# A change to a kernel

A Trainium2 kernel in raw Bass. Each change is traced through the code before it is run; then its result is given, and at the end why.

## The inputs

From the reference program:

~~~python
D_MODEL = 1024
BATCH = 1
SEQ = 256
DEPTH = 1
D_MIX = D_MODEL
HG_WIDTH = D_MIX // 2
HG_DK = 128
HG_DV = 128
HG_HEADS = HG_WIDTH // HG_DV
HG_CHUNK = 64
NSA_WIDTH = D_MIX - HG_WIDTH
NSA_DH = 64
NSA_HEADS = NSA_WIDTH // NSA_DH
NSA_KV_HEADS = 2
NSA_GROUP = NSA_HEADS // NSA_KV_HEADS
CMP_LEN = 32
CMP_STRIDE = 16
SLC_LEN = 64
SLC_TOPK = 16
WIN = 512
Q_BLOCK = 128
PLE_DIM = 256
PEER_HEADS = 8
PEER_NKEYS = 128
PEER_N = PEER_NKEYS * PEER_NKEYS
PEER_DKEY = 256
PEER_TOPK = 16
PEER_TOKEN_BLOCK = 128
EPS = 1e-6
KV_WIDTH = NSA_KV_HEADS * NSA_DH
SPLIT_SIZES = (HG_WIDTH, HG_WIDTH, HG_WIDTH, HG_WIDTH, NSA_WIDTH,
               KV_WIDTH, KV_WIDTH, KV_WIDTH, KV_WIDTH, KV_WIDTH, KV_WIDTH, 3 * NSA_HEADS)
SPLIT_POINTS = tuple(int(v) for v in np.cumsum(SPLIT_SIZES)[:-1])
D_IN = int(sum(SPLIT_SIZES))
DEPTH_2 = 2
SB_HEADS = 8
SB_HEAD_DIM = 64
SB_WIDTH = SB_HEADS * SB_HEAD_DIM
RET_HEADS = 4
RET_HEAD_DIM = 128
RET_WIDTH = RET_HEADS * RET_HEAD_DIM
def setup_inputs(seed=0):
    out = dict(first_inputs(seed))
    for name, value in second_inputs(seed + 1).items():
        if name != "x":
            out[name + "_2"] = value
    return out
def setup_inputs(seed=0):
    import zlib
    import numpy as np
    out = dict(_drawn_inputs(seed))
    spreads = {}
    factors = {'hg_lb_logits': 4.315,
     'hg_out_norm': 3.004,
     'nsa_q_norm': 2.741,
     'nsa_k_norm': 2.976,
     'ple_gate_norm': 8.0,
     'sb_q_gain_2': 8.0,
     'sb_k_gain_2': 8.0,
     'ret_out_gain_2': 7.243,
     'gla_b_alpha_2': 3.708,
     'gla_out_gain_2': 7.808,
     'ffn_norm_g_2': 3.412,
     'ffn_conv_b_2': 8.0}
    for name, (base, spread) in spreads.items():
        noise = np.random.default_rng([zlib.crc32(name.encode()), seed]).standard_normal(out[name].shape)
        drawn = base * np.exp(spread * noise) if base else spread * noise
        out[name] = __import__('jax').numpy.asarray(drawn.astype(out[name].dtype))
    for name, factor in factors.items():
        out[name] = (out[name] * factor).astype(out[name].dtype)
    return out
~~~

## The kernel

This version passes the check below. Parts that the changes do not touch are left out, as marked.

~~~python
from contextlib import ExitStack
import numpy as np
import concourse.bass as bass
from concourse import mybir
F32 = mybir.dt.float32
U32 = mybir.dt.uint32
F32R = mybir.dt.float32r
I32 = mybir.dt.int32
ALU = mybir.AluOpType
ACT = mybir.ActivationFunctionType
X = mybir.AxisListType.X
P = 128
T, D = 256, 1024
TT, KD = T // P, D // P
EPS = 1e-6
BIG = 1e30
CH = 64
# ... lines 18 to 21 left out
NH, NG, DH = 8, 2, 64
CMP_LEN, CMP_STRIDE = 32, 16
NCMP = (T - CMP_LEN) // CMP_STRIDE + 1
PH, NK, TOPK = 8, 128, 16
PAIRS = PH * TOPK
# ... lines 27 to 32 stand in the diff
def v_on_pe(u, b):
    return u < UNITS - 1 or b % 2 == 0
def pe_rows_before(u, b):
    return u * UROWS + (b if u < UNITS - 1 else (b + 1) // 2)
def vec_rows_before(u, b):
    return u * UROWS + b - pe_rows_before(u, b)
# ... lines 39 to 46 left out
G_MIX, G_LB, FIRST_ROWS = 0, 8, 16
G_OUT1, G_PLE, G_MIX2, G_FFN2, G_OUT2, G_OUT3 = 16, 24, (32, 40), (48, 56), 64, 72
G_SBQ, G_SBK, G_NQ, G_KC, G_KS, G_KW, G_BAL, G_COLS = 80, 81, 82, 83, 84, 85, 86, 90
G_ROWS, G_ONE = G_COLS - FIRST_ROWS, G_OUT2
CW_ROWS = 4 * FT
C_COLS = {}
# ... lines 53 to 61 left out
def shape_constants():
# ... lines 63 to 87 left out
    hn = np.arange(NH * NCMP)
# ... lines 89 to 101 left out
CHUNK_AT = {}
for _i, (_n, _c) in enumerate(CHUNKS):
    CHUNK_AT.setdefault(_n, _i)
OWN = 2
# ... lines 106 to 112 stand in the diff
            used = [used[0] + 1, used[1] + 1]
        else:
            plan.append((turn, tuple(used)))
            used[turn] += 1
# ... lines 117 to 128 stand in the diff
        def sb(name, shape, dt=F32):
            return ctx.enter_context(nc.sbuf_tensor(name, shape, dt))
        def sem(name):
            return ctx.enter_context(nc.semaphore(name))
        h = sb("h", [P, TT, D])
        hn = sb("hn", [P, TT, D])
        xT = sb("xT", [P, KD, T])
        with ExitStack() as outside_ffn:
            mixed, proj, arena, k2tok, state, wX = (outside_ffn.enter_context(nc.sbuf_tensor(*t, F32)) for t in (
# ... lines 138 to 149 left out
        ring = sb("ring", [P, RING, 4096])
# ... lines 151 to 153 left out
        gcol = sb("gcol", [P, 96])
        cw = sb("cw", [P, 2, CW_ROWS])
        pe_col = sb("pe_col", [P, 2, CMP_LEN])
        w2 = sb("w2", [DH, 2, DH])
        walpha = sb("walpha", [16, 512])
        gaT = sb("gaT", [16, T])
# ... lines 160 to 166 stand in the diff
        kvc = sb("kvc", [NCMP, 4, DH])
        kcd = sb("kcd", [NCMP, NG, 2, DH])
        kcT = sb("kcT", [P, NG, NCMP])
# ... lines 170 to 173 left out
        gates = sb("gates", [P, TT, 24])
# ... lines 175 to 178 left out
        ps = ctx.enter_context(nc.psum_tensor("ps", [P, 8, 512], F32))
        psf = ps[:].rearrange("p b n -> p (b n)")
        ident = cst[:, slice(*C_COLS["ident"])]
        def cview(name):
            return cst[:, slice(*C_COLS[name])]
        def block(i, n=1):
            return arena[:, i:i + n, :].rearrange("p a n -> p (a n)")
        def grid(ap, b, c):
            return ap.rearrange("p (b c) -> p b c", b=b, c=c)
        def tokens(lo, n, tt=None):
            v = proj[:].rearrange("p (t n) -> p t n", t=TT)
# ... lines 190 to 196 stand in the diff
        p_raw, pT = grid(proj[:, 6144:6656], TT, T), grid(proj[:, 6656:7168], 2, T)
        rows = mixed[:].rearrange("p a n -> p (a n)")
        g_rows, cw_rows, pe_rows = rows[:, 0:P], grid(rows[:, P:3 * P], 2, P), grid(rows[:, 3 * P:5 * P], 2, P)
        first_rows = rows[0:FIRST_ROWS, 5 * P:6 * P]
        w1 = wX[:].rearrange("p (k l m) -> p k l m", k=2, l=CMP_LEN)
        keys_raw, keysT = grid(wX[:, 0:2048], 16, P), grid(wX[:, 2048:4096], 16, P)
        ple = grid(wX[:, 0:2048], TT, D)
        xT_rows = xT[:].rearrange("p (t a) n -> p t (a n)", t=TT)
        v_slots = [mixed[:, 0, :], mixed[:, 1, :], xT_rows[:, 0, :], xT_rows[:, 1, :],
# ... lines 206 to 208 left out
        diags = [state[:, 2, P * j:P * (j + 1)] for j in range(DIAGS)]
        gain_in, ident_in, consts_in, first_in, rows_blank, rows_in, w1_in, small_in, keys_in, p_in = map(sem, (
            "gain_in", "ident_in", "consts_in", "first_in", "rows_blank", "rows_in", "w1_in", "small_in", "keys_in", "p_in"))
        x_in = [sem(f"x_in{tt}") for tt in range(TT)]
        chunk_loaded = [sem(f"chunk_loaded{i}") for i in range(RING)]
        chunk_done = sem("chunk_done")
# ... lines 215 to 220 stand in the diff
        lb_in, lb_exp = sem("lb_in"), sem("lb_exp")
        sig_ready = sem("sig_ready")
        cl_forget, cl_log, cl_diff, cl_exp, cl_ready = map(sem, ("cl_forget", "cl_log", "cl_diff", "cl_exp", "cl_ready"))
        cl_a_done, cl_a_ready, cl_k2_turned, cl_k2_ready = map(sem, (
            "cl_a_done", "cl_a_ready", "cl_k2_turned", "cl_k2_ready"))
        cl_add_done, cl_state_ready, cl_o_done, cl_o_read = map(sem, (
            "cl_add_done", "cl_state_ready", "cl_o_done", "cl_o_read"))
        qk_ready, qk_turned, qk_read = map(sem, ("qk_ready", "qk_turned", "qk_read"))
        blk_ready, hid_done, hid_ready, kvc_done, kvc_ready = map(sem, (
            "blk_ready", "hid_done", "hid_ready", "kvc_done", "kvc_ready"))
        kcd_ready, kc_turned, kcT_ready, vb_done, vb_ready = map(sem, (
            "kcd_ready", "kc_turned", "kcT_ready", "vb_done", "vb_ready"))
        cs_done, cs_shift, cs_exp, pc_ready, pc_turned, pcT_ready, oc_done = map(sem, (
            "cs_done", "cs_shift", "cs_exp", "pc_ready", "pc_turned", "pcT_ready", "oc_done"))
        s_done, s_shift, s_exp, p_turned, pT_ready, pv_done, o_read = map(sem, (
            "s_done", "s_shift", "s_exp", "p_turned", "pT_ready", "pv_done", "o_read"))
        keys_turned, keysT_ready, sk_done, sk_read, ple_turned, pleT_ready = map(sem, (
# ... lines 238 to 241 left out
        u_used, v_pe_used, v_dve_used, diag_ready, slots_taken, units_taken = map(sem, (
# ... lines 243 to 257 left out
        def unit_scores(u):
            return proj[:, 2048 + 512 * u:2048 + 512 * (u + 1)]
# ... lines 260 to 263 left out
        def product_slot(i):
            name, c = CHUNKS[i]
            n = chunk_width(name, c)
            return slot(i)[:, 0:KD * n].rearrange("p (k n) -> p k n", k=KD)
# ... lines 268 to 274 left out
        def read_out(i):
            turn_, used = PLAN[i]
            return pair_read[turn_], used[turn_] + 1
        def unit_free(j):
            before, k = unit_weights(j - 2)[0], (j - 2) % FUNITS
            if k < 2 * FCH and k % 2 == 0:
# ... lines 281 to 288 stand in the diff
        blockctx = ctx.enter_context(nc.Block())
        @blockctx.sync
        def _(sp):
            for tt in range(TT):
                sp.dma_start(h[:, tt, :], a["x"][0, tt * P:(tt + 1) * P, :]).then_inc(x_in[tt], 16)
            for i, (name, c) in enumerate(CHUNKS):
                if i >= RING:
                    sp.wait_ge(chunk_done, i - RING + 1)
                if name == "ple_proj":
                    dst, src = slot(i)[:, 0:2048].rearrange("p (k n) -> p k n", k=2), a["ple_proj"][0].rearrange("(k p) n -> p k n", p=P)
                    sp.dma_start(dst, src).then_inc(chunk_loaded[i % RING], 16)
                elif name.startswith("up"):
                    dst = slot(i).rearrange("p (u k n) -> p u k n", u=2, k=KD)
                    sp.dma_start(dst, weights[name][:, :, :, 256 * c:256 * c + 256].rearrange("p k u n -> p u k n")).then_inc(chunk_loaded[i % RING], 16)
                elif name.startswith("down"):
                    dst = slot(i)[:, 0:2048].rearrange("p (k n) -> p k n", k=2)
                    sp.dma_start(dst, weights[name][:, 2 * c:2 * c + 2, :]).then_inc(chunk_loaded[i % RING], 16)
                else:
                    n = chunk_width(name, c)
                    sp.dma_start(product_slot(i), weights[name][:, :, 512 * c:512 * c + n]).then_inc(chunk_loaded[i % RING], 16)
# ... lines 309 to 312 left out
        def _(pe):
            mm = nc.tensor.matmul
            def turn(name):
# ... lines 316 to 323 stand in the diff
                            last = nc.tensor.transpose(ps[:, 4 + b, (k % 2) * T + tt * P:(k % 2) * T + (tt + 1) * P],
                                                       src[:, tt, k * P:(k + 1) * P], ident)
# ... lines 326 to 331 stand in the diff
            def x_ready(k):
                if turned and k % 2 == 0:
# ... lines 334 to 336 left out
            def begin(i):
                turn_, used = PLAN[i]
                pe.wait_ge(chunk_loaded[i % RING], 16 * (i // RING + 1))
                for side in (0, 1):
                    if turn_ in (None, side) and used[side]:
                        pe.wait_ge(pair_read[side], used[side])
# ... lines 343 to 350 left out
            def by_features(i, tiles, m=P):
                w = product_slot(i)
                for j in range(tiles):
                    o = psf[0:m, 1024 * PLAN[i][0] + T * j:][:, 0:T]
                    for k in range(KD):
                        x_ready(k)
                        last = mm(o, w[:, k, j * P:j * P + m], xT[:, k, :], start=(k == 0), stop=(k == KD - 1))
                return last
            def chunk_products(n, q1, k1, k2):
                pe.wait_ge(cl_ready, n + 1)
                for hd in range(HH):
                    for tt in range(TT):
                        for cc in range(2):
                            at = slice(tt * P + cc * CH, tt * P + cc * CH + CH)
# ... lines 365 to 480 left out
            def scores(u):
                tt, hd = u // NH, u % NH
                nk = (tt + 1) * P
# ... lines 484 to 515 left out
            pe.wait_ge(pcT_ready, 1)
            pe.wait_ge(vb_ready, 1)
            pe.wait_ge(cl_o_read, 1)
# ... lines 519 to 562 stand in the diff
            for tt in range(TT):
                for k in range(2):
                    last = nc.tensor.transpose(ps[:, 0, k * T + tt * P:k * T + (tt + 1) * P], p_raw[:, tt, k * P:(k + 1) * P], ident)
# ... lines 566 to 573 left out
            last.then_inc(chunk_done, 1)
            pe.wait_ge(sk_read, UNITS)
            for u in range(UNITS):
                for b in range(UROWS):
                    if v_on_pe(u, b):
                        n = pe_rows_before(u, b)
# ... lines 580 to 587 stand in the diff
            turn("ple")
            plain_product("ple_gate_w", 2)
            filler(4, 6)
            turn("mix2a")
            i1 = CHUNK_AT["even_w_in"]
            for c in range(3):
                begin(i1 + c)
                by_tokens(i1 + c, 0, 512, 0).then_inc(chunk_done, 1)
# ... lines 596 to 599 left out
            def sticks(u):
                at = slice(DH * (u % 2), DH * (u % 2) + DH)
# ... lines 602 to 759 left out
        def _(act):
            do = nc.scalar.activation
            def squares(name):
                n = NORMS.index(name)
                if name != "mix1":
                    do(std[0:1, ROOTS.index(name), 31:32], ident[0:1, 0:1], ACT.Sqrt)
                parts = [(0, tt, slice(0, D)) for tt in range(TT)]
                if name in BY_CHUNK:
                    parts = [(c, tt, slice(512 * c, 512 * c + 512)) for c in range(2) for tt in range(TT)]
                for part, tt, at in parts:
                    if name == "mix1":
                        act.wait_ge(x_in[tt], 16)
                    elif name == "ple":
                        act.wait_ge(h_ready, tt + 1)
                    elif name == "mix2a":
                        act.wait_ge(h_ready, TT + part + 1)
                    elif name == "mix2b":
                        act.wait_ge(down_read, tt + 1)
                    else:
                        act.wait_ge(*read_out(CHUNK_AT[BY_CHUNK[name]] + part))
                    last = do(hn[:, tt, at], h[:, tt, at], ACT.Square, scale=D ** -0.5, accum_out=ss[:, n, part, tt:tt + 1])
                last.then_inc(ss_ready, 1)
# ... lines 782 to 785 left out
            def root(name, w, p=P):
                k = ROOTS.index(name)
                act.wait_ge(var_ready, k + 1)
                do(std[0:p, k, 0:w], var[0:p, k, 0:w], ACT.Sqrt).then_inc(std_ready, 1)
            def turn(name):
                n, g = TURNS.index(name), TURN_GAIN[name]
                for b in (1, 3):
                    act.wait_ge(turn_done, 4 * n + b + 1)
                    for k in (2 * b, 2 * b + 1):
                        col = G_ONE if g is None else g + k
                        last = do((x_hi if name.startswith("ffn") else xT)[:, k, :], ps[:, 4 + b, (k % 2) * T:(k % 2 + 1) * T], ACT.Copy,
                                  scale=gcol[:, col:col + 1])
                    last.then_inc(xT_act, 1)
# ... lines 799 to 853 left out
            for b, g in enumerate((G_NQ, G_NQ, G_KS, G_KW)):
                act.wait_ge(qk_turned, b + 1)
                dst = block(2)[:, 512 * b:512 * b + 512] if b < 2 else block(6)[:, 512 * (b - 2):512 * (b - 1)]
                do(dst, ps[:, 4 + b, :], ACT.Copy, scale=gcol[:, g:g + 1]).then_inc(qk_read, 1)
# ... lines 858 to 864 left out
            def exps(u):
                tt, hd = u // NH, u % NH
                nk = (tt + 1) * P
                act.wait_ge(s_shift, u + 1)
                for kind in range(2):
# ... lines 870 to 898 stand in the diff
            for side in (0, 1):
                do(ple[:, side, :], pair(side), ACT.Copy).then_inc(pair_read[side], 1)
# ... lines 901 to 905 left out
            for u in range(UNITS):
                part = slice(u * UROWS, (u + 1) * UROWS)
                act.wait_ge(u_used, ROOM + UROWS * (u + 1))
# ... lines 909 to 1040 left out
        def _(dve):
            v = nc.vector
            links = [0]
            def link(ins):
                links[0] += 1
                ins.then_inc(dve_chain, 1)
                dve.wait_ge(dve_chain, links[0])
            def rsqrt(name, src, w, p=P, width=None):
# ... lines 1049 to 1055 left out
                    ins = v.tensor_scalar(var[0:p, k, 0:w], src, 1.0 / width, EPS, ALU.mult, ALU.add)
                ins.then_inc(var_ready, 1)
                dve.wait_ge(std_ready, k + 1)
# ... lines 1059 to 1075 stand in the diff
                    dve.wait_ge(turn_done, 4 * n + b + 1)
                    for k in (2 * b, 2 * b + 1):
                        col = G_ONE if g is None else g + k
                        ins = v.tensor_scalar((x_hi if name.startswith("ffn") else xT)[:, k, :], ps[:, 4 + b, (k % 2) * T:(k % 2 + 1) * T],
                                              gcol[:, col:col + 1], None, ALU.mult)
                    ins.then_inc(xT_dve, 1)
            def residual(name, first_unit=None):
                i1 = CHUNK_AT[name]
                for c in range(2):
                    if c and first_unit is not None:
                        split(first_unit)
                        split(first_unit + 1)
                    dve.wait_ge(chunk_done, i1 + c + 1)
                    o = h[:, :, 512 * c:512 * (c + 1)]
                    v.tensor_tensor(o, o, pair(PLAN[i1 + c][0]).rearrange("p (t n) -> p t n", t=TT), ALU.add)\
                        .then_inc(pair_read[PLAN[i1 + c][0]], 1)
# ... lines 1092 to 1095 left out
            def over(ap, shape):
                return ap.unsqueeze(len(shape) - 1).broadcast_to(shape)
# ... lines 1098 to 1135 left out
            def heads_rms(name, x, sq, n, w):
                link(v.tensor_tensor(sq, x, x, ALU.mult))
                k = ROOTS.index(name)
                link(v.tensor_reduce(std[:, k, 0:n], grid(sq, n, w), X, ALU.add))
                return rsqrt(name, std[:, k, 0:n], n, width=w)
# ... lines 1141 to 1256 left out
            v.tensor_tensor(pc3, pc3, over(cst8[:, 2, :], (P, TT * NH, NCMP)), ALU.mult).then_inc(pc_ready, 1)
            dve.wait_ge(pc_turned, 1)
            v.tensor_copy(pcT.rearrange("p t n -> p (t n)"), ps[0:NH * NCMP, 1, 0:T]).then_inc(pcT_ready, 1)
            def shift(u):
                tt, hd = u // NH, u % NH
                nk = (tt + 1) * P
                dve.wait_ge(s_done, u + 1)
                s_ = grid(block(0, 2)[:, (u % 4) * 512:(u % 4 + 1) * 512], 2, T)[:, :, 0:nk]
# ... lines 1265 to 1273 stand in the diff
                link(v.reciprocal(coef[:, tt, 0:2, :], sums[:, tt]))
                link(v.tensor_tensor(coef[:, tt, 0:2, :], coef[:, tt, 0:2, :], g3[:, 1:3, :], ALU.mult))
# ... lines 1276 to 1302 stand in the diff
            place, pick = (small[:, 256 + 64 * j:320 + 64 * j] for j in range(2))
            halves = [small[:, 384 + UROWS * j:384 + UROWS * (j + 1)] for j in range(3)]
            st = state[:].rearrange("p c n -> p (c n)")
            cand, rest, onehot = st[:, 0:512], st[:, 512:1024], st[:, 1024:2048]
            def best16(src, left, vals, idx, n):
# ... lines 1308 to 1315 left out
                    ins = v.max(vals[:, j, 8:16], left[:, j, :])
                link(ins)
                for j in range(n):
# ... lines 1319 to 1325 stand in the diff
                link(v.tensor_tensor(grid(grid(cand, HPAIR, TOPK * TOPK)[:, hd, :], TOPK, TOPK), over(top_v[:, 2 * hd, :], (P, TOPK, TOPK)),
                                     top_v[:, 2 * hd + 1, :].unsqueeze(1).broadcast_to((P, TOPK, TOPK)), ALU.add))
            def best_sums(hd):
# ... lines 1329 to 1343 left out
            def route(u):
# ... lines 1345 to 1349 left out
                v.tensor_copy(routes[:, u * UROWS:(u + 1) * UROWS], halves[2]).then_inc(idx_ready, 1)
            def products(u, lo, n):
# ... lines 1352 to 1358 stand in the diff
                w3 = grid(w_, HPAIR, TOPK)
                total, share = (small[:, 480 + HPAIR * j:480 + HPAIR * (j + 1)] for j in range(2))
# ... lines 1361 to 1365 left out
                v.tensor_tensor(w_, w_, dots[:, u * UROWS:(u + 1) * UROWS], ALU.mult).then_inc(weights_ready, 1)
                dve.wait_ge(weights_ready, u + 1)
            def weighted_row(u, b):
                n = vec_rows_before(u, b)
# ... lines 1370 to 1378 stand in the diff
                        products(u + 1, b, 1)
                    if not v_on_pe(u, b):
                        weighted_row(u, b)
            for hd in range(HPAIR):
                best_keys(0, hd)
            for hd in range(HPAIR):
# ... lines 1385 to 1395 stand in the diff
            for u in range(UNITS):
                more = u + 2 < UNITS
                if more:
# ... lines 1399 to 1404 stand in the diff
                if more:
                    best_sums(0)
# ... lines 1407 to 1411 left out
                    places(u + 2)
                both_rows(u, 22, 5)
# ... lines 1414 to 1425 stand in the diff
            i1 = CHUNK_AT["ple_gate_w"]
            for c in range(2):
                dve.wait_ge(*read_out(i1 + c))
                g_ = grid(proj[:, c * 1024:(c + 1) * 1024], TT, 512)
                link(v.tensor_tensor(g_, g_, ple[:, :, 512 * c:512 * (c + 1)], ALU.mult))
                v.tensor_tensor(h[:, :, 512 * c:512 * (c + 1)], h[:, :, 512 * c:512 * (c + 1)], g_, ALU.add).then_inc(h_ready, 1)
# ... lines 1432 to 1434 left out
            dve.wait_ge(*read_out(i1))
            dve.wait_ge(*read_out(i1 + 1))
# ... lines 1437 to 1446 left out
            def rope(tt, kind):
                dve.wait_ge(*read_out(i1 + 3 + kind))
                shape = (P, HH, 64)
                at = slice(HH * kind * P, HH * (kind + 1) * P)
# ... lines 1451 to 1581 left out
            for half_ in range(2):
                dve.wait_ge(*read_out(i1 + 5 + half_))
                at = slice(512 * half_, 512 * half_ + 512)
# ... lines 1585 to 1590 left out
        def _(pool):
# ... lines 1592 to 1618 left out
            for half_ in range(2):
                for kind in range(2):
                    pool.dma_start(w1[DH * half_:DH * half_ + DH, kind], a["cmp_w1"][0, kind].rearrange("(l d) m -> d l m", d=DH)).then_inc(w1_in, 16)
            pool.dma_start(w2[:], a["cmp_w2"][0].rearrange("k d m -> d k m")).then_inc(small_in, 16)
# ... lines 1623 to 1630 stand in the diff
                pool.wait_ge(pool_chain, steps + 1)
            def gather_u(u, b):
                pool.wait_ge(u_used, u * UROWS + (b + 1))
                pool.sem_inc(slots_taken, 1)
                pool.indirect_dma_start(arena[:, b % GATHER_SLOTS, :], None, a["peer_u"][0],
                                        bass.IndirectOffsetOnAxis(ap=stage[:, b // TOPK, b % TOPK:b % TOPK + 1], axis=0))\
                    .then_inc(u_landed[b % GATHER_SLOTS], 16)
            def gather_v(u, b, last=False):
                s_ = b % GATHER_SLOTS
                if not last or b < GATHER_SLOTS:
                    pool.wait_ge(v_pe_used, u * UROWS + (b + 1))
                elif v_on_pe(u, b):
                    pool.wait_ge(v_pe_used, ROOM + pe_rows_before(u, b - GATHER_SLOTS) + 1)
# ... lines 1644 to 1685 left out
~~~

## The check

Each version is built for the chip and then run in the instruction-level simulator with its race detector on. The run must end, and the outputs must be finite and agree with the reference within bounds. A version can fail by a data race, a semaphore race, a deadlock, NaN or inf, wrong values, a read of memory that it has not written, or a refusal by the build. The simulator fills memory that was never written with NaN and refuses most reads of bytes that still belong to an earlier tile. The race detector takes semaphore waits and drains, with what follows from them, as order. Queue order serves between TensorE's matmuls and transposes, except in the row-tile case below; on another engine it does not order a compute instruction's write after an earlier compute instruction's read, whatever the distance. It also counts as data races, when nothing orders them, two engines on one PSUM bank and 32-partition quadrant, reads included; two matmuls from different row tiles of one tiling mode into one bank and quadrant; and two Pool instructions in which different Q7 cores both read or both write the same 16 partitions, the cores being counted from each operand's start partition. A wait on an engine's compute instruction covers its earlier compute instructions. Most reads of SBUF or PSUM bytes last written under another tensor's name are refused, padding included.

## Change 1, to the kernel above

~~~diff
--- before.py
+++ after.py
@@ -27,6 +27,8 @@
 HPAIR = 2
 UNITS = PH // HPAIR * TT
 UROWS = HPAIR * TOPK
+PAIR_UNITS = UNITS // TT
+SK_ORDER = [0, 1, PAIR_UNITS, PAIR_UNITS + 1] + [c + PAIR_UNITS * tt for c in range(2, PAIR_UNITS) for tt in range(TT)]
 GATHER_SLOTS = 8
 ROOM = GATHER_SLOTS
 DIAGS = 8
@@ -106,7 +108,7 @@
 def bank_plan():
     used, plan, turn = [0, 0], [], 0
     for name, c in CHUNKS:
-        if name.startswith("down"):
+        if name.startswith("down") or name in ("w_out", "peer_wq"):
             plan.append((OWN, tuple(used)))
         elif name == "ple_proj":
             plan.append((None, tuple(used)))
@@ -117,12 +119,14 @@
             turn = 1 - turn
     return plan
 PLAN = bank_plan()
-ROOTS = ["mix1", "nsa_qk", "hg", "kc", "nsa_o", "peer", "ple", "mix2a", "sbqk", "ret", "ffn2a", "mix2b", "gla", "ffn2b"]
-TURNS = ["mix1", "out1", "peer", "ple", "mix2a", "out2", "ffn2a", "mix2b", "out3", "ffn2b"]
+ROOTS = ["mix1", "nsa_qk", "hg", "kc", "nsa_o0", "peer0", "nsa_o1", "peer1", "ple", "mix2a", "sbqk", "ret", "ffn2a", "mix2b", "gla", "ffn2b"]
+TURNS = ["mix1", "ple", "mix2a", "out2", "ffn2a", "mix2b", "out3", "ffn2b"]
+TILE_TURNS = [("out1", 0), ("peer", 0), ("out1", 1), ("peer", 1)]
+TILE_BANK = {("out1", 0): 2, ("peer", 0): 2, ("out1", 1): 0, ("peer", 1): 2}
 TURN_GAIN = {"mix1": G_MIX, "out1": G_OUT1, "peer": None, "ple": G_PLE, "mix2a": G_MIX2[0], "out2": G_OUT2,
              "ffn2a": G_FFN2[0], "mix2b": G_MIX2[1], "out3": G_OUT3, "ffn2b": G_FFN2[1]}
-BY_CHUNK = {"peer": "w_out", "mix2a": None, "ffn2a": "even_w_out", "ffn2b": "odd_w_out"}
-NORMS = ["mix1", "peer", "ple", "mix2a", "ffn2a", "mix2b", "ffn2b"]
+BY_CHUNK = {"mix2a": None, "ffn2a": "even_w_out", "ffn2b": "odd_w_out"}
+NORMS = ["mix1", "peer0", "peer1", "ple", "mix2a", "ffn2a", "mix2b", "ffn2b"]
 N_ROW_DMAS = 24
 def two_blocks(nc, a, consts, out):
     with ExitStack() as ctx:
@@ -160,7 +164,7 @@
         ss = sb("ss", [P, len(NORMS), 2, TT])
         var = sb("var", [P, len(ROOTS), 32])
         std = sb("std", [P, len(ROOTS), 32])
-        rstd = sb("rstd", [P, len(ROOTS), 32])
+        rstd = std
         lbw = sb("lbw", [P, 6, HH])
         dec = sb("dec", [P, 2, HH * NCH])
         hid = sb("hid", [DH, 4, NCMP])
@@ -190,7 +194,7 @@
             return v[:, :, lo:lo + n] if tt is None else v[:, tt, lo:lo + n]
         def pair(turn):
             return psf[:, turn * 1024:(turn + 1) * 1024]
-        gbc = block(7)
+        gbc = state[:, 2, :]
         vblock = state[0:NH * NCMP, 0, 512:1024].rearrange("p (h d) -> p h d", h=NH)
         pc = state[:, 1, 512:512 + TT * NH * NCMP].rearrange("p (t n) -> p t n", t=TT)
         pcT = state[0:NH * NCMP, 2, 512:512 + TT * P].rearrange("p (t n) -> p t n", t=TT)
@@ -215,6 +219,8 @@
         pair_read = [sem("pair_read0"), sem("pair_read1")]
         cols_turned, cols_ready = sem("cols_turned"), sem("cols_ready")
         h_ready, ss_ready, var_ready, std_ready = map(sem, ("h_ready", "ss_ready", "var_ready", "std_ready"))
+        tile_src, tile_turned, xT_low, xT_high = map(sem, ("tile_src", "tile_turned", "xT_low", "xT_high"))
+        wo_done, res_added, q_done, q_read = map(sem, ("wo_done", "res_added", "q_done", "q_read"))
         src_ready, src1_ready, turn_done, xT_dve, xT_act, rstd_ready = map(sem, (
             "src_ready", "src1_ready", "turn_done", "xT_dve", "xT_act", "rstd_ready"))
         dve_chain, act_chain, pool_chain = map(sem, ("dve_chain", "act_chain", "pool_chain"))
@@ -281,8 +287,7 @@
                 return unit_done, (j - 2) // FUNITS * FCH + k // 2 + 1
             return chunk_done, before + 1
         def after(name):
-            return {"peer": read_out(CHUNK_AT["w_out"] + 1), "ple": (h_ready, 2),
-                    "mix2a": (h_ready, 4), "ffn2a": read_out(CHUNK_AT["even_w_out"] + 1),
+            return {"ple": (h_ready, 2), "mix2a": (h_ready, 4), "ffn2a": read_out(CHUNK_AT["even_w_out"] + 1),
                     "mix2b": (down_read, TT),
                     "ffn2b": read_out(CHUNK_AT["odd_w_out"] + 1),
                     "end": (down_read, 2 * TT)}[name]
@@ -316,8 +321,8 @@
                 n = TURNS.index(name)
                 src = mixed if name.startswith("out") else hn
                 pe.wait_ge(src_ready, n + 1)
-                if name in NORMS and name != "peer":
-                    pe.wait_ge(src1_ready, [m for m in NORMS if m != "peer"].index(name) + 1)
+                if name in NORMS:
+                    pe.wait_ge(src1_ready, [m for m in NORMS if not m.startswith("peer")].index(name) + 1)
                 for b in range(4):
                     for k in (2 * b, 2 * b + 1):
                         for tt in range(TT):
@@ -326,6 +331,17 @@
                     last.then_inc(turn_done, 1)
                 turned.append(n)
             turned = []
+            def tile_turn(name, tt):
+                n, bank = TILE_TURNS.index((name, tt)), TILE_BANK[name, tt]
+                pe.wait_ge(tile_src, n + 1)
+                for k in range(KD):
+                    last = nc.tensor.transpose(ps[:, bank + k // 4, k % 4 * P:(k % 4 + 1) * P],
+                                               (mixed if name == "out1" else hn)[:, tt, k * P:(k + 1) * P], ident)
+                    if k % 4 == 3:
+                        last.then_inc(tile_turned, 1)
+            def tile_ready(name, tt, k):
+                if k % 4 == 0:
+                    pe.wait_ge((xT_low, xT_high)[k // 4], TILE_TURNS.index((name, tt)) + 1)
             def filler(bank, n):
                 for _ in range(n):
                     mm(ps[:, bank, :], ident, cst[:, 0:512], start=True, stop=True)
@@ -519,44 +535,93 @@
             for tt in range(TT):
                 last = mm(ps[:, 2 + tt, :], pcT[:, tt, :], vblock.rearrange("p h d -> p (h d)"), start=True, stop=True)
             last.then_inc(oc_done, 1)
-            for i in range(2, TT * NH + 3):
+            def attention_step(i):
                 if i < TT * NH:
                     scores(i)
                 if i - 2 < TT * NH:
                     weights_turned(i - 2)
                 if i >= 3:
                     weighted(i - 3)
+            def tile_out(tt, steps=()):
+                i1 = CHUNK_AT["w_out"]
+                at = slice(tt * P, (tt + 1) * P)
+                for c in range(2):
+                    begin(i1 + c)
+                    for k in range(KD):
+                        if c == 0:
+                            tile_ready("out1", tt, k)
+                        last = mm(ps[:, 2 + c, :], xT[:, k, at], product_slot(i1 + c)[:, k, :], start=(k == 0), stop=(k == KD - 1))
+                        if k == KD - 1:
+                            last.then_inc(wo_done, 1)
+                            if tt == 1:
+                                pe.sem_inc(chunk_done, 1)
+                        if (c, k) in steps:
+                            attention_step(steps[c, k])
+            def tile_query(c, tt, bank):
+                i1 = CHUNK_AT["peer_wq"] + c
+                begin(i1)
+                for j in range(2 * HPAIR):
+                    for k in range(KD):
+                        if (c, j) == (0, 0):
+                            tile_ready("peer", tt, k)
+                        last = mm(ps[:, bank, j * P:(j + 1) * P], product_slot(i1)[:, k, j * P:(j + 1) * P], xT[:, k, tt * P:(tt + 1) * P],
+                                  start=(k == 0), stop=(k == KD - 1))
+                last.then_inc(q_done, 1)
+                if tt == 1:
+                    pe.sem_inc(chunk_done, 1)
+            def both_queries(c, bank):
+                i1 = CHUNK_AT["peer_wq"] + c
+                begin(i1)
+                for j in range(2 * HPAIR):
+                    for k in range(KD):
+                        last = mm(psf[:, 512 * bank + T * j:][:, 0:T], product_slot(i1)[:, k, j * P:(j + 1) * P], xT[:, k, :],
+                                  start=(k == 0), stop=(k == KD - 1))
+                last.then_inc(q_done, 1)
+                pe.sem_inc(chunk_done, 1)
+            def key_scores(u, n_read):
+                place_, c, tt = SK_ORDER.index(u), u % PAIR_UNITS, u // PAIR_UNITS
+                pe.wait_ge(q_read, n_read)
+                if place_ >= 4:
+                    pe.wait_ge(sk_read, place_ - 3)
+                q_ = grid(proj[:, (c % 2) * 1024:(c % 2 + 1) * 1024], 2 * HPAIR, T)
+                for hc in range(2 * HPAIR):
+                    last = mm(ps[:, 4 + place_ % 4, hc * P:(hc + 1) * P], q_[:, hc, tt * P:(tt + 1) * P], keysT[:, 2 * HPAIR * c + hc, :],
+                              start=True, stop=True)
+                last.then_inc(sk_done, 1)
+            for i in range(2, NH + 6):
+                attention_step(i)
+            tile_turn("out1", 0)
+            tile_out(0, {(0, 3): NH + 6, (0, 7): NH + 7, (1, 3): NH + 8})
+            attention_step(NH + 9)
+            attention_step(NH + 10)
+            pe.wait_ge(keys_in, 16)
+            for hc in range(2 * PH):
+                last = nc.tensor.transpose(psf[:, 2048 + hc * P:2048 + (hc + 1) * P], keys_raw[:, hc, :], ident)
+            last.then_inc(keys_turned, 1)
+            pe.wait_ge(res_added, 2)
+            filler(2, 3)
+            tile_turn("peer", 0)
+            tile_query(0, 0, 2)
+            pe.wait_ge(keysT_ready, 1)
+            key_scores(0, 1)
+            tile_turn("out1", 1)
+            tile_out(1)
+            tile_query(1, 0, 0)
+            key_scores(1, 2)
+            tile_turn("peer", 1)
+            tile_query(0, 1, 1)
+            key_scores(PAIR_UNITS, 3)
+            tile_query(1, 1, 0)
+            key_scores(PAIR_UNITS + 1, 4)
+            for c, bank in ((2, 2), (3, 0)):
+                both_queries(c, bank)
+                for tt in range(TT):
+                    key_scores(c + PAIR_UNITS * tt, c + 3)
             def plain_product(name, n):
                 i1 = CHUNK_AT[name]
                 for c in range(n):
                     begin(i1 + c)
                     by_tokens(i1 + c, 0, 512, 0).then_inc(chunk_done, 1)
-            turn("out1")
-            pe.wait_ge(o_read, 2)
-            plain_product("w_out", 2)
-            pe.wait_ge(keys_in, 16)
-            for hc in range(2 * PH):
-                last = nc.tensor.transpose(psf[:, 2048 + hc * P:2048 + (hc + 1) * P], keys_raw[:, hc, :], ident)
-            last.then_inc(keys_turned, 1)
-            pe.wait_ge(keysT_ready, 1)
-            filler(4, 6)
-            turn("peer")
-            i1 = CHUNK_AT["peer_wq"]
-            for c in range(PH // HPAIR):
-                begin(i1 + c)
-                by_features(i1 + c, 2 * HPAIR).then_inc(chunk_done, 1)
-                pe.wait_ge(*read_out(i1 + c))
-                q_ = grid(proj[:, (c % 2) * 1024:(c % 2 + 1) * 1024], 2 * HPAIR, T)
-                for tt in range(TT):
-                    u = TT * c + tt
-                    if u >= 4:
-                        pe.wait_ge(sk_read, u - 3)
-                    for hc in range(2 * HPAIR):
-                        last = mm(ps[:, 4 + u % 4, hc * P:(hc + 1) * P], q_[:, hc, tt * P:(tt + 1) * P], keysT[:, 2 * HPAIR * c + hc, :],
-                                  start=True, stop=True)
-                    last.then_inc(sk_done, 1)
-            for side in (0, 1):
-                pe.wait_ge(pair_read[side], PLAN[i1 + 4][1][side])
             pe.wait_ge(p_in, 16)
             i1 = CHUNK_AT["ple_proj"]
             begin(i1)
@@ -580,8 +645,9 @@
                         pe.wait_ge(diag_ready, n + 1)
                         pe.wait_ge(v_landed[b % GATHER_SLOTS], 16 * (u * UROWS // GATHER_SLOTS + b // GATHER_SLOTS + 1))
                         for half_ in range(2):
-                            last = mm(ps[:, 4 + 2 * (u % TT) + half_, :], diags[n % DIAGS], v_slots[b % GATHER_SLOTS][:, 512 * half_:512 * half_ + 512],
-                                      start=(u < TT and b == 0), stop=(u >= UNITS - TT and pe_rows_before(u, b + 1) == pe_rows_before(u, UROWS)),
+                            last = mm(ps[:, 4 + 2 * (u // PAIR_UNITS) + half_, :], diags[n % DIAGS], v_slots[b % GATHER_SLOTS][:, 512 * half_:512 * half_ + 512],
+                                      start=(u % PAIR_UNITS == b == 0),
+                                      stop=(u % PAIR_UNITS == PAIR_UNITS - 1 and pe_rows_before(u, b + 1) == pe_rows_before(u, UROWS)),
                                       skip_group_check=True)
                         last.then_inc(v_pe_used, 1)
             filler(0, 4)
@@ -870,29 +936,69 @@
                     e = block(0, 2)[:, (u % 4) * 512 + kind * T:][:, 0:nk]
                     last = do(e, e, ACT.Exp, bias=nmx[:, u, kind:kind + 1], accum_out=sums[:, tt, kind, hd:hd + 1])
                 last.then_inc(s_exp, 1)
-            for i in range(TT * NH + 2):
+            def tile_square(tt, c):
+                act.wait_ge(res_added, 2 * tt + c + 1)
+                at = slice(512 * c, 512 * c + 512)
+                ins = do(hn[:, tt, at], h[:, tt, at], ACT.Square, scale=D ** -0.5, accum_out=ss[:, NORMS.index(f"peer{tt}"), c, tt:tt + 1])
+                if c == 1:
+                    ins.then_inc(ss_ready, 1)
+            def tile_turn(name, tt, halves):
+                n, bank, g = TILE_TURNS.index((name, tt)), TILE_BANK[name, tt], TURN_GAIN[name]
+                for half_ in halves:
+                    act.wait_ge(tile_turned, 2 * n + half_ + 1)
+                    for k in range(4 * half_, 4 * half_ + 4):
+                        col = G_ONE if g is None else g + k
+                        last = do(xT[:, k, tt * P:(tt + 1) * P], ps[:, bank + half_, k % 4 * P:(k % 4 + 1) * P], ACT.Copy,
+                                  scale=gcol[:, col:col + 1])
+                    last.then_inc((xT_low, xT_high)[half_], 1)
+            def weights_copied(u):
+                nk = (u // NH + 1) * P
+                act.wait_ge(p_turned, u + 1)
+                do(block(3)[:, (u % 2) * 512:][:, 0:512].rearrange("p (a n) -> p a n", a=2)[:, :, 0:nk],
+                   ps[:, 6 + u % 2, :].rearrange("p (a n) -> p a n", a=2)[:, :, 0:nk], ACT.Copy).then_inc(pT_ready, 1)
+            def query(n, c, src, tiles=slice(0, TT)):
+                act.wait_ge(q_done, n)
+                dst = proj[:, (c % 2) * 1024:(c % 2 + 1) * 1024].rearrange("p (j t n) -> p j t n", j=2 * HPAIR, t=TT)[:, :, tiles, :]
+                do(dst, src.rearrange("p (j t n) -> p j t n", j=2 * HPAIR, n=P), ACT.Copy).then_inc(q_read, 1)
+            def scores_out(u):
+                place_ = SK_ORDER.index(u)
+                act.wait_ge(sk_done, place_ + 1)
+                do(unit_scores(u), ps[:, 4 + place_ % 4, :], ACT.Copy).then_inc(sk_read, 1)
+            for i in range(TT * NH):
                 if i >= 2:
-                    u = i - 2
-                    nk = (u // NH + 1) * P
-                    act.wait_ge(p_turned, u + 1)
-                    do(block(3)[:, (u % 2) * 512:][:, 0:512].rearrange("p (a n) -> p a n", a=2)[:, :, 0:nk],
-                       ps[:, 6 + u % 2, :].rearrange("p (a n) -> p a n", a=2)[:, :, 0:nk], ACT.Copy).then_inc(pT_ready, 1)
-                if i < TT * NH:
-                    exps(i)
-            root("nsa_o", TT * NH)
-            turn("out1")
+                    weights_copied(i - 2)
+                if i == NH + 3:
+                    root("nsa_o0", NH)
+                exps(i)
+                if i == NH + 5:
+                    tile_turn("out1", 0, (1,))
+            do(std[0:1, ROOTS.index("peer0"), 31:32], ident[0:1, 0:1], ACT.Sqrt)
+            weights_copied(TT * NH - 2)
+            tile_square(0, 0)
+            weights_copied(TT * NH - 1)
+            tile_square(0, 1)
+            root("peer0", 1)
+            tile_turn("peer", 0, (1,))
             act.wait_ge(keys_turned, 1)
             do(wX[:, 2048:4096], psf[:, 2048:4096], ACT.Copy).then_inc(keysT_ready, 1)
-            squares("peer")
-            root("peer", TT)
-            turn("peer")
-            i1 = CHUNK_AT["peer_wq"]
-            for c in range(PH // HPAIR):
-                act.wait_ge(chunk_done, i1 + c + 1)
-                do(proj[:, (c % 2) * 1024:(c % 2 + 1) * 1024], pair(PLAN[i1 + c][0]), ACT.Copy).then_inc(pair_read[PLAN[i1 + c][0]], 1)
-                for u in range(TT * c, TT * (c + 1)):
-                    act.wait_ge(sk_done, u + 1)
-                    do(unit_scores(u), ps[:, 4 + u % 4, :], ACT.Copy).then_inc(sk_read, 1)
+            root("nsa_o1", NH)
+            query(1, 0, ps[:, 2, :], slice(0, 1))
+            scores_out(0)
+            tile_turn("out1", 1, (0, 1))
+            tile_square(1, 0)
+            tile_square(1, 1)
+            root("peer1", 1)
+            query(2, 1, ps[:, 0, :], slice(0, 1))
+            scores_out(1)
+            tile_turn("peer", 1, (0, 1))
+            query(3, 0, ps[:, 1, :], slice(1, 2))
+            scores_out(PAIR_UNITS)
+            query(4, 1, ps[:, 0, :], slice(1, 2))
+            scores_out(PAIR_UNITS + 1)
+            for c, bank in ((2, 2), (3, 0)):
+                query(c + 3, c, psf[:, 512 * bank:512 * bank + 1024])
+                for tt in range(TT):
+                    scores_out(c + PAIR_UNITS * tt)
             act.wait_ge(ple_turned, 1)
             do(pT.rearrange("p k t -> p (k t)"), ps[:, 0, :], ACT.Copy).then_inc(pleT_ready, 1)
             act.wait_ge(chunk_done, CHUNK_AT["ple_proj"] + 1)
@@ -1059,17 +1165,37 @@
                 v.reciprocal(rstd[0:p, k, 0:w], std[0:p, k, 0:w]).then_inc(rstd_ready, 1)
                 dve.wait_ge(rstd_ready, k + 1)
                 return rstd[0:p, k, 0:w]
-            def norm(name, gain=None):
+            def norm(name):
                 n = NORMS.index(name)
                 dve.wait_ge(ss_ready, n + 1)
                 r = rsqrt(name, ss[:, n], TT, width=D)
-                if gain is None:
-                    v.tensor_scalar(hn[:, 0, :], h[:, 0, :], r[:, 0:1], None, ALU.mult).then_inc(src_ready, 1)
-                else:
-                    dve.wait_ge(gain_in, 16)
-                    for tt in range(TT):
-                        ins = v.scalar_tensor_tensor(hn[:, tt, :], h[:, tt, :], r[:, tt:tt + 1], gain, ALU.mult, ALU.mult)
-                    ins.then_inc(src_ready, 1)
+                v.tensor_scalar(hn[:, 0, :], h[:, 0, :], r[:, 0:1], None, ALU.mult).then_inc(src_ready, 1)
+            def tile_root(name, w):
+                k = ROOTS.index(name)
+                dve.wait_ge(std_ready, k + 1)
+                v.reciprocal(rstd[:, k, 0:w], std[:, k, 0:w]).then_inc(rstd_ready, 1)
+                dve.wait_ge(rstd_ready, k + 1)
+                return rstd[:, k, 0:w]
+            def tile_turn(name, tt):
+                n, bank, g = TILE_TURNS.index((name, tt)), TILE_BANK[name, tt], TURN_GAIN[name]
+                dve.wait_ge(tile_turned, 2 * n + 1)
+                for k in range(4):
+                    col = G_ONE if g is None else g + k
+                    ins = v.tensor_scalar(xT[:, k, tt * P:(tt + 1) * P], ps[:, bank, k * P:(k + 1) * P], gcol[:, col:col + 1], None, ALU.mult)
+                ins.then_inc(xT_low, 1)
+            def tile_residual(tt):
+                for c in range(2):
+                    dve.wait_ge(wo_done, 2 * tt + c + 1)
+                    o = h[:, tt, 512 * c:512 * (c + 1)]
+                    v.tensor_tensor(o, o, ps[:, 2 + c, :], ALU.add).then_inc(res_added, 1)
+            def tile_mean(tt):
+                n, k = NORMS.index(f"peer{tt}"), ROOTS.index(f"peer{tt}")
+                dve.wait_ge(ss_ready, n + 1)
+                v.scalar_tensor_tensor(var[:, k, 0:1], ss[:, n, 0, tt:tt + 1], EPS, ss[:, n, 1, tt:tt + 1], ALU.add, ALU.add).then_inc(var_ready, 1)
+            def tile_norm(tt):
+                r = tile_root(f"peer{tt}", 1)
+                dve.wait_ge(gain_in, 16)
+                v.scalar_tensor_tensor(hn[:, tt, :], h[:, tt, :], r, gbc, ALU.mult, ALU.mult).then_inc(tile_src, 1)
             def turn(name):
                 n, g = TURNS.index(name), TURN_GAIN[name]
                 for b in (0, 2):
@@ -1265,9 +1391,13 @@
                 d_ = grid(cview("dist"), TT, T)[:, tt, 0:nk].unsqueeze(1).broadcast_to((P, 2, nk))
                 link(v.scalar_tensor_tensor(s_, d_, -SLOPES[hd], grid(ps[:, 4 + u % 2, :], 2, T)[:, :, 0:nk], ALU.mult, ALU.add))
                 v.tensor_reduce(nmx[:, u, :], s_, X, ALU.max, negate=True).then_inc(s_shift, 1)
+            def gated_blocks():
+                dve.wait_ge(oc_done, 1)
+                for tt in range(TT):
+                    v.tensor_tensor(grid(block(4)[:, 512 * tt:512 * tt + 512], NH, DH), grid(ps[:, 2 + tt, :], NH, DH),
+                                    over(gates[:, tt, :].rearrange("p (h c) -> p c h", c=3)[:, 0, :], (P, NH, DH)), ALU.mult)
             def combine(tt):
                 dve.wait_ge(pv_done, tt + 1)
-                dve.wait_ge(oc_done, 1)
                 dve.wait_ge(s_exp, (tt + 1) * NH)
                 g3 = gates[:, tt, :].rearrange("p (h c) -> p c h", c=3)
                 link(v.tensor_scalar(sums[:, tt], sums[:, tt], 1e-30, None, ALU.max))
@@ -1276,27 +1406,42 @@
                 o = grid(block(4)[:, 512 * tt:512 * tt + 512], NH, DH)
                 b = [grid(block(5)[:, 512 * kind:512 * kind + 512], NH, DH) for kind in range(2)]
                 shape = (P, NH, DH)
-                v.tensor_tensor(o, grid(ps[:, 2 + tt, :], NH, DH), over(g3[:, 0, :], shape), ALU.mult)
                 for kind in range(2):
                     ins = v.tensor_tensor(b[kind], grid(ps[:, kind, :], NH, DH), over(coef[:, tt, kind, :], shape), ALU.mult)
                 ins.then_inc(o_read, 1)
                 dve.wait_ge(o_read, tt + 1)
                 link(v.tensor_tensor(o, o, b[0], ALU.add))
                 link(v.tensor_tensor(o, o, b[1], ALU.add))
-            for u in range(TT * NH):
+            def attention_mean(tt):
+                k = ROOTS.index(f"nsa_o{tt}")
+                o, sq = block(4)[:, 512 * tt:512 * tt + 512], block(5)[:, 0:512]
+                link(v.tensor_tensor(sq, o, o, ALU.mult))
+                link(v.tensor_reduce(std[:, k, 0:NH], grid(sq, NH, DH), X, ALU.add))
+                v.tensor_scalar(var[:, k, 0:NH], std[:, k, 0:NH], 1.0 / DH, EPS, ALU.mult, ALU.add).then_inc(var_ready, 1)
+            def attention_norm(tt):
+                r = tile_root(f"nsa_o{tt}", NH)
+                v.tensor_tensor(grid(mixed[:, tt, 512:1024], NH, DH), grid(block(4)[:, 512 * tt:512 * tt + 512], NH, DH),
+                                over(r, (P, NH, DH)), ALU.mult).then_inc(tile_src, 1)
+            for u in range(NH + 3):
                 shift(u)
-                if u == NH + 2:
-                    combine(0)
-            combine(TT - 1)
-            r = heads_rms("nsa_o", block(4), block(5), TT * NH, DH)
-            for tt in range(TT):
-                ins = v.tensor_tensor(grid(mixed[:, tt, 512:1024], NH, DH), grid(block(4)[:, 512 * tt:512 * tt + 512], NH, DH),
-                                      over(r[:, tt * NH:(tt + 1) * NH], (P, NH, DH)), ALU.mult)
-            ins.then_inc(src_ready, 1)
-            turn("out1")
-            residual("w_out")
-            norm("peer", gbc)
-            turn("peer")
+                if u == 1:
+                    gated_blocks()
+            combine(0)
+            attention_mean(0)
+            shift(NH + 3)
+            attention_norm(0)
+            shift(NH + 4)
+            shift(NH + 5)
+            tile_turn("out1", 0)
+            shift(NH + 6)
+            shift(NH + 7)
+            tile_residual(0)
+            tile_mean(0)
+            tile_norm(0)
+            tile_turn("peer", 0)
+            combine(1)
+            attention_mean(1)
+            attention_norm(1)
             small = k2tok[:].rearrange("p t n -> p (t n)")
             top_v, top_i, top_f = (grid(small[:, 64 * j:64 * j + 64], 2 * HPAIR, TOPK) for j in range(3))
             best_v, best_i = (grid(small[:, 192 + UROWS * j:192 + UROWS * (j + 1)], HPAIR, TOPK) for j in range(2))
@@ -1319,7 +1464,7 @@
                     ins = v.max_index(idx[:, j, 8:16], vals[:, j, 8:16], left[:, j, :])
                 link(ins)
             def best_keys(u, hd):
-                dve.wait_ge(sk_read, u + 1)
+                dve.wait_ge(sk_read, SK_ORDER.index(u) + 1)
                 two = slice(2 * hd, 2 * hd + 2)
                 best16(grid(unit_scores(u), 2 * HPAIR, NK)[:, two], grid(rest, 2 * HPAIR, NK)[:, two], top_v[:, two], top_i.bitcast(U32)[:, two], 2)
                 v.tensor_copy(top_f[:, two], top_i.bitcast(U32)[:, two])
@@ -1352,7 +1497,7 @@
                 for b in range(u * UROWS + lo, u * UROWS + lo + n):
                     row = arena[:, b % GATHER_SLOTS, :]
                     dve.wait_ge(u_landed[b % GATHER_SLOTS], 16 * (b // GATHER_SLOTS + 1))
-                    v.scalar_tensor_tensor(row, row, 1.0, hn[:, u % TT, :], ALU.mult, ALU.mult,
+                    v.scalar_tensor_tensor(row, row, 1.0, hn[:, u // PAIR_UNITS, :], ALU.mult, ALU.mult,
                                            accum_out=dots[:, b:b + 1]).then_inc(u_used, 1)
             def expert_weights(u):
                 w_ = gatew[:, u * UROWS:(u + 1) * UROWS]
@@ -1370,9 +1515,15 @@
                 dve.wait_ge(v_landed[b % GATHER_SLOTS], 16 * (u * UROWS // GATHER_SLOTS + b // GATHER_SLOTS + 1))
                 if n:
                     dve.wait_ge(v_dve_used, n)
-                o = h[:, u % TT, :]
+                o = h[:, u // PAIR_UNITS, :]
                 v.scalar_tensor_tensor(o, v_slots[b % GATHER_SLOTS], gatew[:, u * UROWS + b:u * UROWS + b + 1], o,
                                        ALU.mult, ALU.add).then_inc(v_dve_used, 1)
+            def expert_sum(tt):
+                u = PAIR_UNITS * (tt + 1) - 1
+                dve.wait_ge(v_pe_used, ROOM + pe_rows_before(u, UROWS))
+                if vec_rows_before(u, UROWS):
+                    dve.wait_ge(v_dve_used, vec_rows_before(u, UROWS))
+                v.tensor_tensor(h[:, tt, :], h[:, tt, :], psf[:, 2048 + D * tt:2048 + D * (tt + 1)], ALU.add).then_inc(h_ready, 1)
             def both_rows(u, lo, n):
                 for b in range(lo, lo + n):
                     if u + 1 < UNITS:
@@ -1385,11 +1536,15 @@
                 best_sums(hd)
             places(0)
             route(0)
+            tile_residual(1)
+            tile_mean(1)
+            products(0, 0, 1)
+            tile_norm(1)
             for hd in range(HPAIR):
                 best_keys(1, hd)
             for hd in range(HPAIR):
                 best_sums(hd)
-            products(0, 0, 8)
+            products(0, 1, 7)
             places(1)
             route(1)
             products(0, 8, 24)
@@ -1399,6 +1554,8 @@
                     best_keys(u + 2, 0)
                 expert_weights(u)
                 both_rows(u, 0, 6)
+                if u == PAIR_UNITS:
+                    expert_sum(0)
                 if more:
                     best_keys(u + 2, 1)
                 both_rows(u, 6, 6)
@@ -1414,12 +1571,7 @@
                 if more:
                     route(u + 2)
                 both_rows(u, 27, 5)
-                if u >= UNITS - TT:
-                    tt = u % TT
-                    dve.wait_ge(v_pe_used, ROOM + pe_rows_before(u, UROWS))
-                    if vec_rows_before(u, UROWS):
-                        dve.wait_ge(v_dve_used, vec_rows_before(u, UROWS))
-                    v.tensor_tensor(h[:, tt, :], h[:, tt, :], psf[:, 2048 + D * tt:2048 + D * (tt + 1)], ALU.add).then_inc(h_ready, 1)
+            expert_sum(1)
             dve.wait_ge(h_ready, 2)
             norm("ple")
             turn("ple")
@@ -1623,8 +1775,9 @@
             pool.dma_start(walpha[:], a["gla_w_alpha_2"][0]).then_inc(small_in, 16)
             pool.wait_ge(hid_done, 1)
             pool.dma_start(keys_raw, a["peer_keys"][0].rearrange("h c k d -> k (h c) d")).then_inc(keys_in, 16)
+            pool.wait_ge(oc_done, 1)
             pool.dma_start(gbc, a["ffn_norm"][0].partition_broadcast(P)).then_inc(gain_in, 16)
-            pool.wait_ge(src_ready, 2)
+            pool.wait_ge(tile_src, TILE_TURNS.index(("out1", 1)) + 1)
             pool.dma_start(p_raw, a["p"][0, 0].rearrange("(t p) d -> p t d", p=P)).then_inc(p_in, 16)
             def staged(side, u, half_, steps):
                 pool.tensor_copy(stage[:, 2 * side + half_, :], routes[:, bass.ds(u * UROWS + half_ * TOPK, TOPK)]).then_inc(pool_chain, 1)
~~~

### Trace

1. The hunks in order.
- `PAIR_UNITS` = 4 and `SK_ORDER` = [0,1,4,5,2,6,3,7]; `UNITS` = 8.
- `bank_plan`: `w_out` and `peer_wq` become `OWN`.
- `ROOTS`, `TURNS` and `NORMS` are re-listed; `TILE_TURNS` and `TILE_BANK` are new.
- `rstd = std`; `gbc` moves to `state[:, 2, :]`; eight new semaphores; `after` loses "peer".
- TensorE: `tile_turn`, `tile_out` (banks 2, 3), key transposes into `psf[:, 2048:4096]` (banks 4 to 7), `tile_query`, `both_queries`, `key_scores`; the expert sums go to bank `4 + 2*(u // 4)`.
- ScalarE: `tile_square`, `tile_turn`, `query`, `scores_out`, in a new order.
- VectorE: `gated_blocks`, `attention_mean/norm`, `tile_residual/mean/norm`, `expert_sum`.
- GpSimd: the `gbc` DMA follows `oc_done`; `p_raw` follows `tile_src` 3.

2. Deadlock in the attention tail? Here `NH` = 8. TensorE runs steps 2 to 13 (`weighted(7)` at step 10), then `tile_turn("out1", 0)` needs `tile_src` 1.
- VectorE gives it after `shift(10)`, `combine(0)`, `attention_mean(0)`, `shift(11)`, `attention_norm(0)`. That needs the root, which ScalarE takes at i = 11 after `weights_copied(9)` (turned at step 11) and `exps(10)`.
- Step 13 turns weights 11 (needs `exps(11)`, after `shift(11)`) and runs `weighted(10)` (copied at i = 12). All of this is reachable.
- In `tile_out(0)`, k = 0 needs `xT_low` 1, given after `shift(13)`. k = 4 needs `xT_high` 1, given after `exps(13)`; the ScalarE iteration 13 copies weights 11. No cycle here.
- Steps 14 to 18 need `exps(12..15)` and copies 11 to 15. ScalarE runs `tile_square(0, 0)` before `weights_copied(15)`; it needs `res_added` 1, after `shift(15)` and `wo_done` 1, and TensorE issues `scores(15)` and the `wo_done` 1 matmul before step 17. This closes.

3. Order of the counted semaphores. `var_ready` runs nsa_o0, peer0, nsa_o1, peer1 on VectorE and the roots follow the same order on ScalarE, matching `ROOTS` 4 to 7. `ss_ready` runs mix1, peer0, peer1, ple. `tile_src` runs out1/0, peer/0, out1/1, peer/1, all on VectorE. `xT_low` is raised by VectorE for n = 0, 1 and by ScalarE for n = 2, 3; the transposes for n = 2 follow TensorE's wait `xT_low >= 2`, so the two sources are ordered.

4. Banks 2 and 3.
- `gated_blocks` reads them after `oc_done`; the out1/0 transposes wait `tile_src` 1, a later VectorE instruction.
- Bank 2 is read by VectorE and bank 3 by ScalarE. The first matmul into bank 2 waits `xT_low`; bank 3 is written at c = 1, after the `xT_high` wait.
- peer/0 follows `pe.wait_ge(res_added, 2)`. `tile_query(0,0,2)` waits `xT_low` 2.
- `tile_out(1)` rewrites bank 2 after `q_read` 1 in `key_scores(0, 1)`, and bank 3 after `xT_high` 2.
- peer/1 waits `tile_src` 4, which follows `tile_residual(1)`. `both_queries(2, 2)` follows `xT_low/xT_high` 4. Each rewrite has its wait.

5. Banks 0 and 1. out1/1 waits `tile_src` 3, after `combine(1)` read them. `tile_query(1,0,0)` follows `xT_low` 3; `tile_query(0,1,1)` follows `xT_high` 3; `tile_query(1,1,0)` follows `q_read` 2. `both_queries(3, 0)` follows `q_read` 5. The removed `pair_read` waits before the `p_raw` transposes into bank 0 are replaced by `q_read` 6 in `key_scores(3, 6)`. Whether `weighted(8)` waits `o_read` 1 is in lines left out.

6. Key transposes over banks 4 to 7. Do they race the last readers? Banks 4, 5 are last read by `shift(15)`, and step 17 turns weights from `exps(15)`, which waited `s_shift` 16. Banks 6, 7 are last read by `weights_copied(15)`, and `weighted(15)` at step 18 consumes that copy. Both waits inside those functions are left out; the data flow needs them. `key_scores(0)` follows `keysT_ready`. Place 4 waits `sk_read` 1 for bank 4, place 7 waits 4 for bank 7.

7. `xT` rewrites. The peer/0 write follows transposes issued after `tile_out(0)`, and waiting on `tile_turned` covers those matmuls. Tile 1 columns are disjoint from tile 0. peer/1 follows `tile_out(1)` in the same way.

8. Query buffer `proj[:, 0:2048]`. `query(5, c=2)` overwrites the c = 0 area and waits `q_done` 5, issued after `key_scores(4)`, its last reader. `query(6)` likewise follows `key_scores(5)`. The layout `(j t n)` equals `grid(..., 4, T)` with tile offset `tt*P`. `unit_scores(u)` spans 2048 to 6144, below `p_raw`. Unit u is now tile `u // 4`, key chunk `u % 4`, consistently in `key_scores`, `products`, `weighted_row` and the bank index. The bodies of `places` and `route` are left out.

9. Same-engine hazards on VectorE.
- `attention_mean` writes `sq` over `b[0]` after the linked adds.
- The `gated_blocks` writes carry no increment, but later links in `shift` cover them before `o + b[0]`.
- With `rstd = std`, the reciprocal runs in place after `std_ready`. ScalarE's root overwrites the reduce result after `var_ready`, raised by its reader. The warm-up write at column 31 lies outside every width used in the new code.
- `expert_sum(0)` at u = 4 reads banks 4, 5 after `v_pe_used >= 8 + 128`, while TensorE writes banks 6, 7. `vec_rows_before(3, 32)` = 0, so no vector row has touched `h[:, 0]`. `expert_sum(1)` waits 8 + 224 + 16 = 248 and `v_dve_used` 16.

10. `gbc` in `state[:, 2, :]` overlaps `pcT`, whose last readers raise `oc_done`. It also overlaps `diags`. `st[:, 0:2048]` stays below it if a row holds 1024 elements, as `state[..., 0, 512:1024]` suggests. The diag writes need `weights_ready`, after `tile_norm(1)`; those writer lines are left out.

11. Routing now starts before tile 1 is finished. Do gathers overwrite live bytes?
- `gather_u` writes `arena` rows 0 to 7 after `route(0)`. Their readers include `exps`, `weighted(15)` (covered by `pv_done` 2) and `attention_norm(1)`, all ahead of `route(0)` on VectorE with links between.
- `v_slots` holds `mixed[:, 0/1]` and `xT_rows`. `xT` is read until `both_queries(3, 0)`, which comes before `sk_done` 7 and 8, while `route(0)` needs only `sk_read` 1. `gather_v` waits `v_pe_used >= u*32 + b + 1`, so it depends on an initial credit of `ROOM`. The line granting that credit is left out. The queries were also still running during `route(0)` in the earlier order, so the deciding line is among those not printed.
- `products(0, 0, 1)` before `tile_norm(1)` needs the gather, which GpSimd reaches after `tile_src` 3, already given. No cycle.

12. Weight ring. `w_out` slots are held until `tile_out(1)`, and TensorE needs `peer_wq` chunk 0 before that, so chunks i, i+1, i+2 must be resident together. Chunk i+2 loads once `chunk_done >= i + 3 - RING`, so `RING >= 3` is needed. Chunk i+3 is needed after both `w_out` increments. `RING` is left out. `pe.sem_inc(chunk_done, 1)` is a sequencer instruction, and the Trainium skill's page "PSUM — Partial Sum Buffer" warns that such an increment fires on dispatch, not on completion. The DMA `sp.wait_ge(chunk_done, i - RING + 1)` then overwrites the slot that `last = mm(..., product_slot(i1 + c)...)` reads. The only earlier waits on TensorE (`xT_high` 3 for `w_out`) cover the transposes, not these matmuls. No wait on `wo_done` or `q_done` stands before the increment, so the slot reload is not ordered after its readers.

13. Weighing. Counts, banks and the deadlock trace close. Step 12 leaves a write after read on the ring slot, first at `w_out` chunk 0 in `tile_out(1)`, on every schedule, unless the detector treats the sequencer increment as covering earlier matmuls. The uncounted `RING` and `v_slots` credit rank below it. The forecast is a data race.

Verdict before the run: it fails with a data race (chance of passing: 36 in 100).

### Result

The version failed with a data race.

~~~text
RaceCondition: Single-core race (core 0)
WRITE(ring) without proper synchronization with prior op READ(ring) which is PE instruction #633, but this WRITE is only synchronized with PE instructions through #632. The current op is SDMA packets on HWDGE queue of SP (qSPDynamicHW) engines 0,1,2,3,4,5,6,7,8,9,10,11,12,13,14,15 (#12 on engine 0).
Prior Instruction I-979 :  PE Matmult wait:S[xT_low]>=3 out=[dt.float32@ps_set+1024:[[4096, 128], [1, 512]]] in=[dt.float32@ring_set+4096:[[12288, 128], [1, 512]], dt.float32@xT_set+128:[[2048, 128], [1, 128]]] start_tensor_calc=True stop_tensor_calc=False tile_size=(128, 128) tile_position=(0, 0) 
Current Instruction I-72 :  SP DMACopy wait:S[chunk_done]>=8 out=[dt.float32@ring_set+4096:[[12288, 128], [512, 8], [1, 512]]] in=[dt.float32@in_peer_wq_set+512:[[2048, 128], [262144, 8], [1, 512]]] queue=qSPDynamicHW mode=Copy oob_is_err=True cce_op=AluOpType.bypass single_packet=False ant_dge_precooked=True  update:S[chunk_loaded1]+=16
~~~

## Trying a fix

Step 12 found it: PE #633 reads `ring` slot 1, `w_out` chunk 0, while SP's `peer_wq` load after `chunk_done>=8` overwrites it. Each of the three `pe.sem_inc(chunk_done, 1)` lines needs a preceding completion wait, since its matmul already increments `wo_done` or `q_done`.

~~~diff
--- before.py
+++ after.py
@@ -555,4 +555,5 @@
                             last.then_inc(wo_done, 1)
                             if tt == 1:
+                                pe.wait_ge(wo_done, c + 3)
                                 pe.sem_inc(chunk_done, 1)
                         if (c, k) in steps:
@@ -569,4 +570,5 @@
                 last.then_inc(q_done, 1)
                 if tt == 1:
+                    pe.wait_ge(q_done, c + 3)
                     pe.sem_inc(chunk_done, 1)
             def both_queries(c, bank):
@@ -578,4 +580,5 @@
                                   start=(k == 0), stop=(k == KD - 1))
                 last.then_inc(q_done, 1)
+                pe.wait_ge(q_done, c + 3)
                 pe.sem_inc(chunk_done, 1)
             def key_scores(u, n_read):
~~~

Each release now follows completion of the slot's last matmul. `wo_done` reaches 3 and 4 in `tile_out(1)`; `q_done` reaches 3 and 4 for tile 1, then 5 and 6, so `c + 3` fits everywhere. The waits depend only on TensorE work already issued and add no cycle. The main risk is a second race hidden behind this one, likeliest at the gather credits in left-out lines. Chance of passing: 70 in 100.

The patched version passed the check.

The run confirms the cure in the simulator; the patched version was not run on a chip. The waits add more order than the release needs: TensorE's later instructions are held until its own matmul completes. "Each of the three … needs a preceding completion wait" is too strict: an increment on the matmul itself also orders the reload. No run tested the `tile_query` and `both_queries` hunks alone.

## Why change 1 failed

The deciding rule is from the Trainium skill, "PSUM — Partial Sum Buffer": a sequencer-side increment waits for dispatch, not completion, so it belongs on the producing instruction. In the original kernel the releases rode on matmuls, as in `by_features(...).then_inc(chunk_done, 1)`. By that page a chip is exposed too: the DMA may overwrite weights still being read (not run).

The trace in hindsight. Step 12 decided it, and step 13 named the place.

The result settles that `RING` is 3, the minimum step 12 derived, and that the detector does not let `pe.sem_inc` cover earlier matmuls that TensorE has not waited for, the doubt step 13 left open. Steps 5, 6, 8, 10 and 11 rested on left-out lines: the waits in `weighted` and `weights_turned`, the bodies of `places` and `route`, the diag writers, the initial `v_pe_used` credit. The patched version keeps that code and passes, so the `v_slots` doubt of step 11 is no fault in the simulator; that settles nothing about the chip. No second fault showed.

To carry over. When an increment releases a buffer, to a DMA or to another engine, check that it is on the last instruction that reads the buffer, follows a wait that implies that instruction's completion, or, for a compute reader, is on a later compute instruction of the same engine or on or behind its drain. A standalone `pe.sem_inc` with no such wait and no drain before it is not a completion signal.
